# A change to a kernel

A Trainium2 kernel in raw Bass. Each change is traced through the code before it is run; then its result is given, and at the end why.

## The inputs

From the reference program:

~~~python
D_MODEL = 2048
BATCH = 1
SEQ = 128
DEPTH = 2
DEC_BATCH = 1
DEC_SEQ = 256
PAST_LEN = 128
GRID_W = 64
HEAD_DIM = 64
ATTN_W = D_MODEL // 2
N_HEADS = ATTN_W // HEAD_DIM
N_KV_HEADS = 4
GQA_GROUP = N_HEADS // N_KV_HEADS
KV_W = N_KV_HEADS * HEAD_DIM
POOL_W = D_MODEL // 4
POOL_WINDOWS = (2, 4, 8, 16)
POOL_GROUPS = len(POOL_WINDOWS)
POOL_GW = POOL_W // POOL_GROUPS
CONV_W = D_MODEL // 4
CONV_K = 31
MIX_W = ATTN_W + POOL_W + CONV_W
IN_W = ATTN_W + 2 * KV_W + POOL_W + 2 * CONV_W
WINDOW = 128
BLOCK = 128
D_FF = 4 * D_MODEL
ROPE_BASE = 10000.0
EPS = 1e-6
NEG = -1e30
kernel_name = 'hybrid_pool_swa_conformer_flow_step'
_drawn_inputs = setup_inputs
def setup_inputs(seed: int = 0) -> dict:
    key = jax.random.key(seed)
    ks = jax.random.split(key, 24)
    def nrm(k, shape, scale):
        return jax.random.normal(k, shape, jnp.float32) * scale
    return {
        'x_prompt': nrm(ks[0], (BATCH, SEQ, D_MODEL), 1.0),
        'x_sample': nrm(ks[1], (DEC_BATCH, DEC_SEQ, D_MODEL), 1.0),
        'cache_k': nrm(ks[2], (DEC_BATCH, DEPTH, PAST_LEN, N_KV_HEADS, HEAD_DIM), 1.0),
        'cache_v': nrm(ks[3], (DEC_BATCH, DEPTH, PAST_LEN, N_KV_HEADS, HEAD_DIM), 1.0),
        'c': nrm(ks[4], (DEC_BATCH, D_MODEL), 1.0),
        'c_ctx': nrm(ks[5], (D_MODEL,), 1.0),
        'w_ada': nrm(ks[6], (DEPTH, D_MODEL, 6 * D_MODEL), D_MODEL ** -0.5),
        'b_ada': nrm(ks[7], (DEPTH, 6 * D_MODEL), 0.02),
        'g_pre1': 1.0 + nrm(ks[8], (DEPTH, D_MODEL), 0.02),
        'g_post1': 1.0 + nrm(ks[9], (DEPTH, D_MODEL), 0.02),
        'g_pre2': 1.0 + nrm(ks[10], (DEPTH, D_MODEL), 0.02),
        'g_post2': 1.0 + nrm(ks[11], (DEPTH, D_MODEL), 0.02),
        'w_in': nrm(ks[12], (DEPTH, D_MODEL, IN_W), D_MODEL ** -0.5),
        'sink': nrm(ks[13], (DEPTH, N_HEADS), 0.5),
        'w_pool': nrm(ks[14], (DEPTH, POOL_GROUPS, POOL_GW, POOL_GW), POOL_GW ** -0.5),
        'pool_scale': 1.0 + nrm(ks[15], (DEPTH, POOL_W), 0.1),
        'conv_dw': nrm(ks[16], (DEPTH, CONV_K, CONV_W), CONV_K ** -0.5),
        'conv_b': nrm(ks[17], (DEPTH, CONV_W), 0.02),
        'conv_ln_g': 1.0 + nrm(ks[18], (DEPTH, CONV_W), 0.02),
        'conv_ln_b': nrm(ks[19], (DEPTH, CONV_W), 0.02),
        'w_conv_pw': nrm(ks[20], (DEPTH, CONV_W, CONV_W), CONV_W ** -0.5),
        'w_out': nrm(ks[21], (DEPTH, MIX_W, D_MODEL), MIX_W ** -0.5),
        'w_mlp1': nrm(ks[22], (DEPTH, D_MODEL, D_FF), D_MODEL ** -0.5),
        'w_mlp2': nrm(ks[23], (DEPTH, D_FF, D_MODEL), D_FF ** -0.5),
    }
def setup_inputs(seed=0):
    import zlib
    import numpy as np
    out = dict(_drawn_inputs(seed))
    spreads = {}
    factors = {'g_pre1': 2.946,
     'g_post1': 4.326,
     'g_pre2': 4.622,
     'g_post2': 4.843,
     'sink': 64.0,
     'conv_b': 7.116,
     'conv_ln_g': 8.0,
     'conv_ln_b': 8.0,
     'cache_k': 8.0,
     'cache_v': 8.0}
    for name, (base, spread) in spreads.items():
        noise = np.random.default_rng([zlib.crc32(name.encode()), seed]).standard_normal(out[name].shape)
        drawn = base * np.exp(spread * noise) if base else spread * noise
        out[name] = __import__('jax').numpy.asarray(drawn.astype(out[name].dtype))
    for name, factor in factors.items():
        out[name] = (out[name] * factor).astype(out[name].dtype)
    return out
~~~

## The kernel

This version passes the check below. Parts that the changes do not touch are left out, as marked.

~~~python
from contextlib import ExitStack
import concourse.bass as bass
from concourse import mybir
F32 = mybir.dt.float32
F32R = mybir.dt.float32r
ALU = mybir.AluOpType
ACT = mybir.ActivationFunctionType
AX_X = mybir.AxisListType.X
P = 128
D = 2048
DEPTH = 2
CTX, LAT = 128, 256
TOK = CTX + LAT
GROUPS = ((0, 0, CTX), (1, CTX, TOK))
DT = D // P
# ... lines 16 to 18 left out
TAPS = 31
CONV_UNITS = 26
# ... lines 21 to 26 left out
CHUNK = 8
CHUNKS = D_FF // P // CHUNK
NC = 512
TT = TOK // P
Q_IN, Q_OUT, Q_MLP = 0, 12, 20
Q_CHUNK = 8
Q_LAYER = Q_MLP + CHUNKS * Q_CHUNK
B_IN, B_MLP = 0, 12
# ... lines 35 to 49 left out
WIDE_BLOCKS = ({0: ((0, 20, 1), (1, 0, 2), (1, 1, 2)), 4: ((1, 8, 3), (1, 9, 3), (1, 10, 3))},
               {0: ((1, 20, 1),), 4: ()})
def half_of_quad(layer, lo, blocks=3):
    return {k: 2 * s + h for s in range(min(blocks, len(WIDE_BLOCKS[layer][lo]))) for h, k in enumerate(WIDE_QUADS[s])}
def blocks_of_chunk(layer, lo, blocks=3):
    return min(blocks, len(WIDE_BLOCKS[layer][lo]))
def turn_quad(layer, lo, blocks=3):
    n = blocks_of_chunk(layer, lo, blocks)
    return WIDE_TURNS[n - 1] if n else None
def turns_before(layer, lo, i):
    return i + (TURNS + layer * (LATE_TURNS + 1) + lo)
def wide_before(layer, lo, i, slot):
    return i * len(WIDE_BLOCKS[layer][lo]) + (ADA_WIDE * layer + 3 * lo * (1 - layer) + slot)
# ... lines 63 to 69 left out
BANK_ACC, BANK_ADA = 4, 7
# ... lines 71 to 78 left out
LAT_BANKS = ((0, 1), (2, 7), (4, 5), (6, 3))
# ... lines 80 to 84 left out
STEPS = [(pair, what) for pair in range(HEADS // 2) for what in range(3)]
LAST = len(STEPS)
AHEAD = 4
ADA_STEPS = 3 * (ADA_BLOCKS - ADA_MIX) // 2
ROW_CHUNKS = (256, 384, 512, 896)
def taps_at(u):
    done = [min(4 * TAPS, -(-4 * TAPS * max(v, 0) // CONV_UNITS)) for v in (u, u + 1)]
# ... lines 92 to 98 left out
        self.engine, self.sem, self.n = engine, sem, 0
# ... lines 100 to 107 left out
def backbone(nc, x_prompt, x_sample, cache_k, cache_v, c, c_ctx, w_ada, b_ada, g_pre1, g_post1, g_pre2,
# ... lines 109 to 111 left out
    with ctx:
# ... lines 113 to 130 left out
        h_hi = new("h_hi", [DT, TOK], F32R)
        h_lo = new("h_lo", [DT, TOK], F32R)
# ... lines 133 to 137 left out
        full = new("full", [DT, TOK])
        hid_hi = at("hid_hi", [CHUNK, TOK], F32R, t_at)
        hid_lo = at("hid_lo", [CHUNK, TOK], F32R, t_at + 4 * CHUNK * TOK)
# ... lines 141 to 179 left out
        rot = at("rot", [4, LAT], F32, t_off(prob_n))
        ck = at("ck", [256], F32, t_off(prob_n + 4 * LAT))
        k_out = at("k_out", [256], F32, t_off(prob_n + 4 * LAT + 256))
        cos_t = at("cos_t", [LAT], F32, t_off(2 * prob_n))
        sin_t = at("sin_t", [LAT], F32, t_off(2 * prob_n + LAT))
# ... lines 185 to 188 left out
        rot2 = at("rot2", [4, LAT], F32, t_off(o_pw))
# ... lines 190 to 220 left out
        ps = ctx.enter_context(nc.psum_tensor("ps", [P, 8, 512], F32))
        gate_rows = nc.dram_tensor("gate_rows", [2 * DEPTH, 2, D], F32).ap()
        def sems(names):
            return [sem(n) for n in names.split()]
        raw_landed = [sem(f"raw_landed{s}") for s in range(SLOTS)]
        ada_landed = [sem(f"ada_landed{s}") for s in range(SLOTS)]
        aside_landed = [sem(f"aside_landed{s}") for s in range(SLOTS)]
        hi_ready, lo_ready, unit_used, acc_free = sems("hi_ready lo_ready unit_used acc_free")
        acc_done, acc_added, side_done, side_free = sems("acc_done acc_added side_done side_free")
        f_done, f_added, f_squared, gates_turned, gates_copied, rows_stored, gates_landed, gate_done, coefs_ready = sems(
            "f_done f_added f_squared gates_turned gates_copied rows_stored gates_landed gate_done coefs_ready")
# ... lines 232 to 237 stand in the diff
        rows_landed, sinks_landed, consts_ready = sems("rows_landed sinks_landed consts_ready")
        prompt_landed, sample_landed = sems("prompt_landed sample_landed")
        rows_turned, cond_raw, cond_sig, cond_ready, x_turned, x_copied = sems(
            "rows_turned cond_raw cond_sig cond_ready x_turned x_copied")
        x_updated, full_ready, h_hi_ready, h_ready = sems("x_updated full_ready h_hi_ready h_ready")
        conv_w_landed, pads_ready, sig_ready, conv_ready, ln_sum, cen_ready, csq_ready, csq_used = sems(
            "conv_w_landed pads_ready sig_ready conv_ready ln_sum cen_ready csq_ready csq_used")
        glu_ready, edge_landed = sems("glu_ready edge_landed")
        masks_ready = sem("masks_ready")
        lnv_ready, lnstd_ready, ln_ready, silu_sig, conv_act, pw_ready, pw_hi, pw_done = sems(
            "lnv_ready lnstd_ready ln_ready silu_sig conv_act pw_ready pw_hi pw_done")
        pool_summed, pooled, pool_mm, pool_hi, pool_done = sems("pool_summed pooled pool_mm pool_hi pool_done")
        rope_landed, cachev_landed, kv_turned, v_ready, ck_turned, ck_taken, kd_ready, kv_out = sems(
            "rope_landed cachev_landed kv_turned v_ready ck_turned ck_taken kd_ready kv_out")
        s_ready, nb_ready, s_read, p_ready, rden_ready, pn_ready, t_ready, pt_ready, o_ready, o_taken, o_hi, o_done = sems(
            "s_ready nb_ready s_read p_ready rden_ready pn_ready t_ready pt_ready o_ready o_taken o_hi o_done")
        relu_ready, sqh_ready, hidh_ready, hid_ready, facc_zero = sems("relu_ready sqh_ready hidh_ready hid_ready facc_zero")
        y_stored, c_landed, c_turned = sems("y_stored c_landed c_turned")
        dve_chain, pool_chain = sems("dve_chain pool_chain")
        def quad(layer, phase):
            return layer * Q_LAYER + phase
        def blk(layer, phase):
            return layer * B_LAYER + phase
        def per_token(t, n, lo=0, hi=TOK):
            return t[:, lo:hi].unsqueeze(1).to_broadcast([P, n, hi - lo])
        def wide(w, j):
            return w[:, j % 4, :, :].rearrange("p a b -> p (a b)").rearrange("p (k n) -> p k n", k=2)
        def tokens(t):
            return slice(P * t, P * t + P)
        def ctx_turned(p, g):
            return 8 * (p - 1) + g + 1
# ... lines 269 to 277 stand in the diff
            def load_unit(j, q, src, skew=0):
                sp.wait_ge(lo_ready, 4 * q + (j - 3 + skew))
                sp.dma_start(raw[:, j % 4, :, :], src).then_inc(raw_landed[j % 4], 16)
            def load_wide(j, q, w, layer, row, col, wait=True):
                if wait:
# ... lines 283 to 290 left out
            def load_ada_late(b, j):
                sp.wait_ge(ada_used, wide_before(0, 4, 3, 2) * 8 + (4 * (ADA_BLOCKS + b) + j - 3))
                src = w_ada[1, 1024 * b + 2 * P * j:1024 * b + 2 * P * j + 2 * P, LATE_BLOCK * NC:LATE_BLOCK * NC + NC]
                sp.dma_start(wide(ada_raw, j), src.rearrange("(k p) n -> p k n", p=P)).then_inc(ada_landed[j], 16)
            def load_ada_wide(layer, lo, i, b, j):
                sp.wait_ge(ada_used, wide_before(layer, lo, i, 0) * 8 + (4 * (ADA_BLOCKS + b) + j - 3))
                of, begin, step = WIDE_BLOCKS[layer][lo][b // 2]
                src = w_ada[of, 1024 * (b % 2) + 2 * P * j:1024 * (b % 2) + 2 * P * j + 2 * P, bass.ds(i * (step * NC) + begin * NC, NC)]
# ... lines 299 to 301 left out
            def load_blocks(layer, w, q, col, ada, first_ada=False):
                for j in range(8):
                    load_unit(j, q, part(w, layer, 512 * (j % 4), col + UC * (j // 4)))
                    if ada is not None and j >= 4:
                        load_ada(0, ada, 0, j % 4)
                    elif ada is not None and not first_ada:
                        load_ada(0, ada - 2, 1, j)
# ... lines 309 to 399 left out
        def _(pool):
# ... lines 401 to 410 left out
            def ctx_lows(p):
                for g in range(4):
                    kts = slice(4 * g, 4 * g + 4)
# ... lines 414 to 417 left out
                    nc.gpsimd.tensor_tensor(h_lo[:, kts, tokens(0)], full[:, kts, tokens(0)], h_hi[:, kts, tokens(0)].bitcast(F32),
                                            ALU.subtract).then_inc(ctx_lo, 1)
            for layer in range(DEPTH):
                if layer == 0:
                    pool.wait_ge(h_ready, 8)
                else:
                    ctx_lows(2 * layer)
                    pool.wait_ge(ctx_lo, 4 * 2 * layer)
                    pool.wait_ge(norm_lo, 4 * 2 * layer)
# ... lines 427 to 443 left out
                pool.wait_ge(acc_free, blk(layer, 6))
# ... lines 445 to 470 left out
                done = layer * LAST
                def normalise(s):
                    n, k = (TOK if STEPS[s][1] else CTX), s % 2
                    pool.wait_ge(rden_ready, done + s + 1)
                    nc.gpsimd.tensor_tensor(prob[:, k, :, 0:n], prob[:, k, :, 0:n], rden[:, k, :].unsqueeze(2).to_broadcast([P, 2, n]),
                                            ALU.mult).then_inc(pn_ready, 1)
                def out_low(s):
                    pair, what = STEPS[s]
                    pool.wait_ge(o_hi, done + s + 1)
                    nc.gpsimd.tensor_tensor(h_lo[:, pair, tokens(what)], o_sb[:, s % 2, :], h_hi[:, pair, tokens(what)].bitcast(F32),
                                            ALU.subtract).then_inc(o_done, 1)
# ... lines 482 to 487 left out
                pool.wait_ge(ctx_lo, 4 * (2 * layer + 1))
                pool.wait_ge(norm_lo, 4 * (2 * layer + 1))
# ... lines 490 to 493 left out
        def _(act):
            def w_high(j, q, to=None):
                act.wait_ge(raw_landed[j % 4], 16 * (q + (j // 4 + 1)))
                dst = w_hi if to is None else to
                nc.scalar.activation(dst[:, j % 4, :, :], raw[:, j % 4, :, :], ACT.Copy).then_inc(hi_ready, 1)
# ... lines 499 to 527 left out
            def copy_out(pair, tile):
                nc.scalar.activation(z[:, bass.ds(tile, 2), :], ps[:, 2 * pair:2 * pair + 2, 0:TOK], ACT.Copy).then_inc(acc_free, 1)
            def two_out(tile):
                return {3: lambda: copy_out(0, tile), 7: lambda: copy_out(1, tile + 2)}
            def h_high(i):
                act.wait_ge(full_ready, i + 1)
                nc.scalar.activation(h_hi[:, 2 * i:2 * i + 2, :], full[:, 2 * i:2 * i + 2, :], ACT.Copy).then_inc(h_hi_ready, 1)
# ... lines 535 to 553 left out
            def modulate(kt, a, b, src, layer, k, shift):
                return nc.scalar.activation(full[:, kt, a:b], src, ACT.Identity, scale=coef[:, k, kt, a // P > 0:(a // P > 0) + 1],
                                            bias=mods[:, layer, shift + kt, a // P > 0:(a // P > 0) + 1])
            def modulate_ctx(p, g, *how):
                act.wait_ge(xt_ready, ctx_turned(p, g))
                for i in range(4):
                    last = modulate(4 * g + i, 0, CTX, ps[:, CTX_BANKS[g], P * i:P * i + P], *how)
                last.then_inc(full_act, 1)
            def modulate_lat(p, g, *how):
                act.wait_ge(xt_ready, lat_turned(p, g))
# ... lines 564 to 569 stand in the diff
            def high_lat(p, g):
                act.wait_ge(full_act, lat_full(p, g))
                act.wait_ge(full_dve, lat_full(p, g))
                nc.scalar.activation(h_hi[:, 4 * g:4 * g + 4, CTX:TOK], full[:, 4 * g:4 * g + 4, CTX:TOK], ACT.Copy).then_inc(norm_hi, 1)
            def close_stage(r, q, layer, k, shift):
                p, how = r + 1, (layer, k, shift)
# ... lines 576 to 582 left out
                square_x(r, 1)
                square_f(r, 3, 2)
                root_x(p, 1)
                root_f(r, 2)
                act.wait_ge(coefs_ready, 2 * r + 2)
                modulate_ctx(p, 0, *how)
# ... lines 589 to 597 stand in the diff
                act.wait_ge(unit_used, 4 * q + 4)
                w_high(3, q + 1)
                high_ctx(p, 2)
                modulate_lat(p, 2, *how)
                high_lat(p, 2)
                high_ctx(p, 3)
                modulate_lat(p, 3, *how)
                high_lat(p, 3)
# ... lines 606 to 623 left out
            for g in range(12):
                b, j = divmod(g, 4)
                act.wait_ge(x_turned, g + 1)
                nc.scalar.activation(full[:, 4 * j:4 * j + 4, P * b:P * b + P],
                                     ps[:, X_BANKS[g % 2], :].rearrange("p (t n) -> p t n", n=P), ACT.Copy).then_inc(x_copied, 1)
# ... lines 629 to 633 left out
            for layer in range(DEPTH):
# ... lines 635 to 642 left out
                else:
                    with act.Fori(0, 2) as i:
                        eight_units(quad(layer, Q_IN) + i * 2, two_out(i * 4 + CA0))
                act.wait_ge(acc_free, blk(layer, 4))
                nc.scalar.activation(z[:, CG0:CG0 + 4, :], z[:, CG0:CG0 + 4, :], ACT.Sigmoid).then_inc(sig_ready, 1)
                for k, tile in enumerate((PU0, K0, Q0)):
                    eight_units(quad(layer, Q_IN + 4) + k * 2, two_out(tile))
# ... lines 650 to 671 left out
                nc.scalar.activation(vt[:, 2, :], ps[:, 5, 0:256], ACT.Copy).then_inc(v_ready, 1)
                nc.scalar.activation(k_out[:, :], ps[:, 5, 256:512], ACT.Copy).then_inc(v_ready, 1)
                store_gates(2 * layer)
                for t in range(4):
                    act.wait_ge(pw_ready, 4 * layer + t + 1)
                    nc.scalar.activation(h_hi[:, 12 + t, :], ps[:, t, 0:TOK], ACT.Copy).then_inc(pw_hi, 1)
                done = layer * LAST
                def exps(s):
                    pair, what = STEPS[s]
                    n, k = (TOK if what else CTX), s % 2
                    act.wait_ge(nb_ready, done + s + 1)
                    if done + s >= 2:
                        act.wait_ge(t_ready, done + s - 1)
# ... lines 685 to 689 left out
                def out_high(s):
                    pair, what = STEPS[s]
                    act.wait_ge(o_taken, done + s + 1)
                    nc.scalar.activation(h_hi[:, pair, tokens(what)], o_sb[:, s % 2, :], ACT.Copy).then_inc(o_hi, 1)
                def side_copy(n, t):
                    if t < 2:
                        act.wait_ge(side_done, 8 * layer + 2 * n + t + 1)
                    else:
                        act.wait_ge(unit_used, 4 * (quad(layer, Q_OUT) + n) + 4)
# ... lines 699 to 701 left out
                    nc.scalar.activation(dst, ps[:, BANK_ACC + t, :], ACT.Copy).then_inc(side_free, 1)
# ... lines 703 to 724 left out
                def relu_out(pair, tile, ch, b):
                    hidden = ch * 4 + b
                    nc.scalar.activation(z[:, 16:18, :], ps[:, 2 * pair:2 * pair + 2, 0:TOK], ACT.Relu).then_inc(acc_free, 1)
                    act.wait_ge(acc_free, blk(layer, B_MLP + 1) + ch * B_CHUNK + b)
                    act.wait_ge(hid_ready, hidden + (32 * layer + 1))
                    nc.scalar.activation(z[:, 18:20, :], z[:, 16:18, :], ACT.Square).then_inc(sqh_ready, 1)
                    act.wait_ge(sqh_ready, hidden + (32 * layer + 1))
                    nc.scalar.activation(hid_hi[:, bass.ds(tile, 2), :], z[:, 18:20, :], ACT.Copy).then_inc(hidh_ready, 1)
# ... lines 733 to 746 left out
                act.wait_ge(hid_ready, 32 * (layer + 1) + 1)
# ... lines 748 to 755 left out
        def _(dve):
            chain = Chain(dve, dve_chain)
            nc.vector.memset(rden[:, 0, 1:2], 0.0).then_inc(hid_ready, 1)
            for i in range(TT):
                nc.vector.memset(row_sum[:, i // 2, i % 2:i % 2 + 1], 0.0).then_inc(acc_added, 1)
            def w_low(j, q, spare=False, skew=0):
                high, low = (e_hi, e_lo) if spare else (w_hi, w_lo)
                dve.wait_ge(hi_ready, 4 * q + (j + 1 + skew))
                nc.vector.tensor_tensor(low[:, j % 4, :, :], raw[:, j % 4, :, :], high[:, j % 4, :, :].bitcast(F32),
                                        ALU.subtract).then_inc(lo_ready, 1)
# ... lines 766 to 781 left out
            def products(block, b, j, mark0, turned, turns, slot):
                n, k0 = block * 2 + (ADA_BLOCKS + b), mark0 + 3 * (4 * b + j)
                begin = b % 2 == 0 and j == 0
# ... lines 785 to 816 left out
            def chunk_mods(layer, lo, i, n):
                for slot in range(n):
                    of, begin, step = WIDE_BLOCKS[layer][lo][slot]
                    block_mods(turns_before(layer, lo, i), n, slot, of, i * (4 * step) + 4 * begin)
            def eight_units(q, before=None, after=None, prefetch=8):
                for j in range(8):
# ... lines 823 to 826 left out
                    for f in (after or {}).get(j, ()):
# ... lines 828 to 866 left out
            def modulate(kt, a, b, src, layer, k, shift):
                return nc.vector.tensor_scalar(full[:, kt, a:b], src, coef[:, k, kt, a // P > 0:(a // P > 0) + 1],
                                               mods[:, layer, shift + kt, a // P > 0:(a // P > 0) + 1], ALU.mult, ALU.add)
            def modulate_ctx(p, g, *how):
                dve.wait_ge(xt_ready, ctx_turned(p, g))
                for i in range(4):
                    last = modulate(4 * g + i, 0, CTX, ps[:, CTX_BANKS[g], P * i:P * i + P], *how)
                last.then_inc(full_dve, 1)
            def modulate_lat(p, g, *how):
                dve.wait_ge(xt_ready, lat_turned(p, g))
# ... lines 877 to 882 stand in the diff
                nc.vector.tensor_tensor(h_lo[:, kts, CTX:TOK], full[:, kts, CTX:TOK], h_hi[:, kts, CTX:TOK].bitcast(F32),
                                        ALU.subtract).then_inc(norm_lo, 1)
            def last_quad(r, n):
                return quad(r // 2, Q_OUT + 4 if r % 2 == 0 else Q_MLP + (CHUNKS - 1) * Q_CHUNK + 4) + n
            def close_stage(r, before, layer, k, shift, q):
                p, how = r + 1, (layer, k, shift)
# ... lines 889 to 895 left out
                    sum_squares_x(r, t - 1)
                    sum_squares_f(r, t)
                    norm_x(p, t - 1)
                    update_x(r, t)
                dve.wait_ge(coefs_ready, 2 * r + 2)
# ... lines 901 to 909 stand in the diff
                for g in (2, 3):
                    modulate_lat(p, g, *how)
                    low_lat(p, g)
            def turned_gates(r, bank, col):
                dve.wait_ge(gates_turned, r + 1)
# ... lines 915 to 948 left out
            def rows_mods(n):
                tile = DT * (n % 2) + 4 * (n // 2)
                dve.wait_ge(ada_turned, 2 * n + 2)
                for b in range(2):
                    kts = slice(tile + 2 * b, tile + 2 * b + 2)
                    nc.vector.tensor_tensor(mods[:, 0, kts, :],
                                            ps[:, ADA_FIRST[n % 2], 4 * b:4 * b + 4].rearrange("p (t g) -> p t g", g=2),
                                            pb[:, 0, kts].unsqueeze(2).to_broadcast([P, 2, 2]), ALU.add).then_inc(mods_ready, 1)
            def first_rows(c):
                quad_kts = slice(4 * c, 4 * c + 4)
# ... lines 959 to 971 left out
                for i in (2 * c, 2 * c + 1):
                    kts = slice(2 * i, 2 * i + 2)
# ... lines 974 to 976 left out
                    nc.vector.tensor_tensor(h_lo[:, kts, :], full[:, kts, :], h_hi[:, kts, :].bitcast(F32),
                                            ALU.subtract).then_inc(h_ready, 1)
# ... lines 979 to 983 left out
            for layer in range(DEPTH):
# ... lines 985 to 1016 left out
                for i in range(3):
                    after = {j: [lambda c=c: tap(c) for c in taps_at(8 * i + j)] for j in range(8)}
# ... lines 1019 to 1028 left out
                def center():
                    dve.wait_ge(ln_sum, layer + 1)
                    chain.link(nc.vector.tensor_scalar(rstd[:, :], ps[:, BANK_SUM, 0:TOK], 1.0 / 512, None, ALU.mult))
                    nc.vector.tensor_tensor(act_in[:, :, :], conv[:, :, :], per_token(rstd, 4), ALU.subtract).then_inc(cen_ready, 1)
# ... lines 1033 to 1053 left out
                def pool_low():
                    for g in range(4):
                        dve.wait_ge(pool_hi, 4 * layer + g + 1)
                        nc.vector.scalar_tensor_tensor(out=h_lo[:, 8 + g, :], in0=ps[:, g, 0:TOK],
                                                       scalar=pa[:, layer, POOL_S + g:POOL_S + g + 1],
                                                       in1=h_hi[:, 8 + g, :].bitcast(F32), op0=ALU.mult, op1=ALU.subtract).then_inc(pool_done, 1)
# ... lines 1060 to 1082 left out
                after = {j: [lambda c=c: tap(c) for c in taps_at(24 + j)] for j in range(8)}
# ... lines 1084 to 1091 left out
                for t in range(4):
                    dve.wait_ge(pw_hi, 4 * layer + t + 1)
                    nc.vector.tensor_tensor(h_lo[:, 12 + t, :], ps[:, t, 0:TOK], h_hi[:, 12 + t, :].bitcast(F32), ALU.subtract).then_inc(pw_done, 1)
                dve.wait_ge(masks_ready, 2 * (layer + 1))
                done = layer * LAST
                def stats(s):
                    pair, what = STEPS[s]
                    k = s % 2
                    dve.wait_ge(s_ready, done + s + 1)
# ... lines 1101 to 1107 left out
                    nc.vector.tensor_tensor(sink_in[:, k, :], nbias[:, k, :], nsinks[:, layer, 2 * pair:2 * pair + 2], ALU.subtract).then_inc(nb_ready, 1)
                def denominator(s):
                    k = s % 2
                    dve.wait_ge(p_ready, done + s + 1)
                    chain.link(nc.vector.tensor_tensor(row_sum[:, k, :], row_sum[:, k, :], sink_e[:, k, :], ALU.add))
                    nc.vector.reciprocal(rden[:, k, :], row_sum[:, k, :]).then_inc(rden_ready, 1)
                def turned_out(s):
                    pair, what = STEPS[s]
                    dve.wait_ge(t_ready, done + s + 1)
# ... lines 1117 to 1121 left out
                def take_out(s):
                    dve.wait_ge(o_ready, done + s + 1)
                    if done + s >= 2:
                        dve.wait_ge(o_done, done + s - 1)
# ... lines 1126 to 1171 left out
                def hidden_low(tile, n):
                    dve.wait_ge(hidh_ready, n + 1)
                    nc.vector.tensor_tensor(hid_lo[:, bass.ds(tile, 2), :], z[:, 18:20, :], hid_hi[:, bass.ds(tile, 2), :].bitcast(F32),
                                            ALU.subtract).then_inc(hid_ready, 1)
                def ada_products(lo, i, b, j, mark0):
                    products(wide_before(layer, lo, i, 0), b, j, mark0, flipped, turns_before(layer, lo, i), b // 2)
                def add_acc(ch, n, t):
# ... lines 1179 to 1181 left out
                    if t < 2:
                        dve.wait_ge(acc_done, ch * 8 + (56 * layer + 2 * n + t + 1))
                    else:
                        dve.wait_ge(unit_used, ch * (4 * Q_CHUNK) + 4 * quad(layer, Q_MLP + 4 + n) + 4)
                    dve.wait_ge(acc_added, i + 3)
                    dst = facc[:, place(n), t, :]
                    nc.vector.tensor_tensor(dst, dst, ps[:, BANK_ACC + t, :], ALU.add).then_inc(acc_added, 1)
                last_layer = layer == DEPTH - 1
                def mlp_quad(lo, i, k, mark0, adds=None, blocks=3):
                    ch, halves = i + lo, half_of_quad(layer, lo, blocks)
                    with_products = k + 1 in halves
                    late = with_products and k >= 4
                    for j in range(4):
                        if k == 3 and j == 3:
                            hidden_low(2 * k, ch * 4 + (k + 32 * layer))
                        tail = blocks < 3 and k == 6 and not last_layer
                        if tail and j == 3:
                            early_units(ch * Q_CHUNK + quad(layer, Q_MLP + k + 2))
# ... lines 1200 to 1203 left out
                        w_low(j, ch * Q_CHUNK + quad(layer, Q_MLP + k + 1), blocks < 3 and k == 6 and j < 3,
                              TAIL_SKEW if tail and j == 3 else 0)
                        if k < 3 and j == 3:
                            hidden_low(2 * k, ch * 4 + (k + 32 * layer))
                        if with_products and not (late and j == 2):
                            ada_products(lo, i, halves[k + 1], j, mark0)
                        if k == turn_quad(layer, lo, blocks) and j == 3:
                            chunk_mods(layer, lo, i, blocks_of_chunk(layer, lo, blocks))
                r, ch = 2 * layer + 1, CHUNKS - 1
                for lo, hi in PARTS:
                    n0, marks_each = chain.n, 12 * len(half_of_quad(layer, lo))
                    with dve.Fori(0, hi - lo) as i:
                        for k in range(Q_CHUNK):
# ... lines 1217 to 1220 left out
                    chain.n = n0 + (hi - lo) * marks_each
# ... lines 1222 to 1228 left out
                for k in range(4):
                    mlp_quad(lo, ch - lo, k, n1, None, 2)
                    if k == 0:
                        turned_gates(r, BANK_ADA, 0)
                dve.wait_ge(acc_added, 84 * (layer + 1) + 3)
                for n in range(3):
# ... lines 1235 to 1237 left out
                    mlp_quad(lo, ch - lo, 4 + n, n1, add_n, 2)
# ... lines 1239 to 1241 left out
                if not last_layer:
                    close_stage(r, other_chunks, layer + 1, 0, SH1, quad(layer + 1, 0))
                else:
                    for t in range(TT):
                        add_f(r, 3, t, other_chunks)
                        gate_f(r, 3, t)
                        sum_squares_f(r, t)
                        update_x(r, t)
# ... lines 1250 to 1258 stand in the diff
                                                    start=begin and k == 0 and i == 0, stop=end and k == 3 and i == 2)
                last.then_inc(unit_used, 1)
            def unit_tok(j, q, kt, hi, lo, t, begin, end, bank=BANK_ACC, spare=False):
                high, low = (e_hi, e_lo) if spare else (w_hi, w_lo)
                for k in range(2):
                    for i, (v, w) in enumerate(((hi, high), (lo, high), (hi, low))):
                        last = nc.tensor.matmul(ps[:, bank + t, :], v[:, kt + k, tokens(t)], wide(w, j)[:, k, :],
                                                start=begin and k == 0 and i == 0, stop=end and k == 1 and i == 2)
                return last
            def unit_all(j, q, kt, hi, lo, free, done, bank=BANK_ACC):
                pe.wait_ge(lo_ready, 4 * q + (j + 1))
                for t in range(TT):
                    if j == 0:
                        free(t)
                    last = unit_tok(j, q, kt, hi, lo, t, j == 0, j == 3, bank)
                    if done and j == 3 and t < 2:
                        last.then_inc(done, 1)
                last.then_inc(unit_used, 1)
# ... lines 1277 to 1280 left out
            def close_stage(r, q, kt0, hi, lo, free, beside=None, before=None, begun=0):
                for n in range(3):
                    for j in range(0 if n else begun, 4):
                        if before:
                            before(n, j)
                        unit_all(j, q + n, kt0 + 2 * j, hi, lo, (lambda t, n=n: free(n, t)), f_done, F_BANKS[n])
                        if beside:
                            beside(n, j)
                for t in range(TT):
                    free(3, t)
                    for j in range(4):
                        if t == 0:
                            pe.wait_ge(lo_ready, 4 * (q + 3) + (j + 1) + (TAIL_SKEW if j == 3 and r < 2 * DEPTH - 1 else 0))
                        last = unit_tok(j, q + 3, kt0 + 2 * j, hi, lo, t, j == 0, j == 3, F_BANKS[3], j < 3)
# ... lines 1295 to 1297 left out
                        last.then_inc(f_done, 1)
            def keep_warm(n, bank):
                for i in range(n):
                    nc.tensor.matmul(ps[:, bank, P:2 * P], ident[:, :], cond_all[:, 0:P], start=True, stop=True)
            def turn_block(t, kt, bank, col):
                return nc.tensor.matmul(ps[:, bank, col:col + P], x[:, t, P * kt:P * kt + P], diag[:, t, :], start=True, stop=True)
            def turn_lat(t, g):
                for i in range(4):
                    last = turn_block(t, 4 * g + i, LAT_BANKS[g][i // 2], LAT * (i % 2) + P * (t - 1))
                return last
            def turn_x(p):
                pe.wait_ge(xn_ready, 3 * (p - 1) + 1)
                for g in range(4):
                    for i in range(4):
                        last = turn_block(0, 4 * g + i, CTX_BANKS[g], P * i)
                    last.then_inc(xt_ready, 1)
                pe.wait_ge(mods_ready, (TURNS, TURNS + ADA_WIDE - 1, TURNS + ADA_WIDE)[p - 1])
                pe.wait_ge(gates_copied, p)
                pe.wait_ge(xn_ready, 3 * (p - 1) + 2)
                turn_lat(1, 0)
                turn_lat(1, 1)
                keep_warm(FILL, LAT_BANKS[0][0])
# ... lines 1320 to 1331 stand in the diff
                batch = 0 if w < BATCHES[1][0] else 1
                first, n = BATCHES[batch]
                begin, end = w == first and v == 0, w == first + n - 1 and v == 3
                for u in (2 * v, 2 * v + 1):
                    pe.wait_ge(ada_landed[u % 4], 16 * (2 * w + u // 4 + 1 - ADA_ASIDE))
                if begin:
# ... lines 1338 to 1341 left out
                for u in (2 * v, 2 * v + 1):
                    for k in range(2):
                        g = 2 * (u % 2) + k
                        last = nc.tensor.matmul(ps[32 * g:32 * g + 32, BANK_ADA, :], cond_at(2 * u + k, w - first),
                                                wide(ada_raw, u)[:, k, :], start=begin, stop=end)
# ... lines 1347 to 1373 left out
            def turn_sums(blocks, n):
                pe.wait_ge(sums_folded, blocks + n)
                pe.wait_ge(mods_ready, blocks + TURNS)
                moving = cond[:, :, 2:2 + 2 * n].rearrange("p (t r) m -> p r t m", r=4)
                for r in range(4):
# ... lines 1379 to 1391 stand in the diff
                        after[j]()
            pe.wait_ge(consts_ready, 3)
            pe.wait_ge(c_landed, 32)
            nc.tensor.transpose(ps[:, BANK_SUM, 0:2 * DT], c_rows[0:2 * DT, :], ident[0:2 * DT, 0:2 * DT]).then_inc(c_turned, 1)
            pe.wait_ge(cond_ready, 1)
# ... lines 1397 to 1402 left out
            def turn_first_x(g):
                b, j = divmod(g, 4)
# ... lines 1405 to 1410 left out
            def unit_rows(u, part):
# ... lines 1412 to 1414 left out
                for k, t in ((part // 2, 2 * (part % 2)), (part // 2, 2 * (part % 2) + 1)):
                    for i, (w, v) in enumerate(((w_hi, h_hi), (w_hi, h_lo), (w_lo, h_hi))):
# ... lines 1417 to 1437 left out
            for u in range(PAIRS - 2, PAIRS):
                for part in range(4):
                    unit_rows(u, part)
            for layer in range(DEPTH):
                first = layer == 0
# ... lines 1443 to 1450 stand in the diff
                else:
                    two_blocks(quad(layer, Q_IN + 4), blk(layer, B_IN + 4), after={1: lambda: turn_sums(wide_before(0, 4, 3, 2), 1)})
                    with pe.Fori(1, 3) as i:
                        two_blocks(quad(layer, Q_IN + 4) + i * 2, blk(layer, B_IN + 4) + i * 2)
                def ln_sums():
# ... lines 1456 to 1468 left out
                two_blocks(quad(layer, Q_IN + 10), blk(layer, B_IN + 10), ADA_QKV // 2 + 3 if first else None,
                           after={2: turn_then_sums, 4: ln_squares})
# ... lines 1471 to 1479 left out
                for g in range(4):
                    pe.wait_ge(acc_free, blk(layer, B_MLP) - (1 if g < 2 else 0))
# ... lines 1482 to 1494 left out
                done = layer * LAST
                def scores(s):
                    pair, what = STEPS[s]
                    a, b = (TOK - LAT, 512) if what else (0, CTX)
                    if s:
                        pe.wait_ge(s_read, done + s)
                    for e in range(2):
                        half = slice(64 * e, 64 * e + 64)
                        last = nc.tensor.matmul(ps[:, e, 0:b - a], z[half, pair, P * what:P * what + P],
                                                kd[half, pair // 2, a:b], start=True, stop=True)
                    last.then_inc(s_ready, 1)
                def turn(s):
                    pair, what = STEPS[s]
                    pe.wait_ge(pn_ready, done + s + 1)
                    if done + s >= 1:
                        pe.wait_ge(pt_ready, done + s)
                    if done + s >= 2:
                        pe.wait_ge(o_taken, done + s - 1)
# ... lines 1513 to 1517 left out
                def mix(s):
                    pair, what = STEPS[s]
                    kv = pair // 2
                    blocks = (1, 2, 3) if what else (0,)
                    pe.wait_ge(pt_ready, done + min(s + 2, LAST))
                    if done + s >= 1:
                        pe.wait_ge(o_taken, done + s)
# ... lines 1525 to 1529 left out
                def side_piece(c):
# ... lines 1531 to 1536 left out
                    last = unit_tok(j, q, 8 + 2 * j, h_hi, h_lo, t, j == 0, j == 3)
# ... lines 1538 to 1541 left out
                def out_piece(c):
                    j, t = divmod(c - 48, TT)
                    q = quad(layer, Q_OUT + 4)
                    if t == 0:
                        pe.wait_ge(lo_ready, 4 * q + (j + 1))
                        pe.wait_ge(o_done, done + 6 * (j + 1))
                    if j == 0:
                        pe.wait_ge(side_free, 12 * layer + 9 + t + 1)
                    last = unit_tok(j, q, 2 * j, h_hi, h_lo, t, j == 0, False)
# ... lines 1551 to 1554 left out
                def step(i):
# ... lines 1556 to 1558 left out
                    ada = first and i < ADA_STEPS
                    if i < LAST:
                        scores(i)
                        any_piece(2 * i + AHEAD)
                        if ada:
# ... lines 1564 to 1568 left out
                    if i < LAST + 2:
# ... lines 1570 to 1572 left out
                        if ada and what == 0:
# ... lines 1574 to 1586 left out
                    step(i)
                def out_before(n, j):
                    if n == 0:
                        pe.wait_ge(o_done, done + LAST)
                def out_taken(n, t):
                    if n > 1:
# ... lines 1593 to 1623 stand in the diff
                    if k == 0:
                        pe.wait_ge(mods_ready, TURNS + (wide_before(0, 4, 3, 0) if layer == 0 else ADA_WIDE + 4))
                        turn_gates(r, 3, BANK_ADA, 0)
                    if k == 1:
                        pe.wait_ge(gates_copied, r + 1)
                def last_hidden(n, j):
                    if n == 0:
                        pe.wait_ge(hid_ready, 32 * (layer + 1) - 3 + j + 1)
                def last_taken(n, t):
                    if n == 0:
                        pe.wait_ge(acc_added, 84 * (layer + 1) + t + 1)
                    elif n > 1:
                        pe.wait_ge(f_added, 12 * r + 3 * (n - 2) + t + 1)
                def last_beside(n, j):
                    if 4 + n == turn_quad(layer, lo, 2) and j == 2:
                        turn_sums(wide_before(layer, lo, ch - lo, 0), blocks_of_chunk(layer, lo, 2))
                close_stage(r, quad(layer, Q_MLP) + ch * Q_CHUNK + 4, 0, hid_hi, hid_lo, last_taken, last_beside, last_hidden)
# ... lines 1641 to 1645 left out
_OUTS = [(1, CTX, D), (1, LAT, D), (1, DEPTH, CTX, KV_HEADS, HD), (1, DEPTH, CTX, KV_HEADS, HD)]
def shape_tables():
# ... lines 1648 to 1650 left out
    token = np.arange(LAT)
    pos = np.stack([token // grid_w, token % grid_w]).astype(np.float32)
    cos, sin = np.empty((P, LAT), np.float32), np.empty((P, LAT), np.float32)
# ... lines 1654 to 1658 left out
    for g, w in enumerate(POOL_WINDOWS):
        for s, length in enumerate((CTX, LAT)):
# ... lines 1661 to 1680 left out
~~~

## The check

Each version is built for the chip and then run in the instruction-level simulator with its race detector on. The run must end, and the outputs must be finite and agree with the reference within bounds. A version can fail by a data race, a semaphore race, a deadlock, NaN or inf, wrong values, a read of memory that it has not written, or a refusal by the build. The simulator fills memory that was never written with NaN and refuses most reads of bytes that still belong to an earlier tile.

## Change 1, to the kernel above

~~~diff
--- before.py
+++ after.py
@@ -232,6 +232,7 @@
         sum_f_ready, std_f_ready, x_squared, sum_x_ready, std_x_ready, xn_ready = sems(
             "sum_f_ready std_f_ready x_squared sum_x_ready std_x_ready xn_ready")
         xt_ready, full_act, full_dve, norm_hi, norm_lo, ctx_hi, ctx_lo = sems("xt_ready full_act full_dve norm_hi norm_lo ctx_hi ctx_lo")
+        first_full, first_hi, first_lo = sems("first_full first_hi first_lo")
         x0_squared, x0_var, x0_std, x0_ready = sems("x0_squared x0_var x0_std x0_ready")
         ada_used, ada_copied, ada_turned, mods_ready, sums_flipped, sums_folded = sems(
             "ada_used ada_copied ada_turned mods_ready sums_flipped sums_folded")
@@ -269,9 +270,9 @@
         def lat_turned(p, g):
             return 8 * (p - 1) + 4 + g + 1
         def ctx_full(p, g):
-            return 6 * (p - 1) + g // 2 + 1
+            return 6 * (p - 1) + (1 if g < 2 else 3)
         def lat_full(p, g):
-            return 6 * (p - 1) + 2 + g + 1
+            return 6 * (p - 1) + (3 + g if g else 2)
         block = ctx.enter_context(nc.Block())
         @block.sync
         def _(sp):
@@ -564,6 +565,15 @@
                 for i in range(2):
                     last = modulate(4 * g + i, CTX, TOK, ps[:, LAT_BANKS[g][0], LAT * i:LAT * i + LAT], *how)
                 last.then_inc(full_act, 1)
+            def first_lat(p, *how):
+                act.wait_ge(xt_ready, lat_turned(p, 0))
+                modulate(0, CTX, TOK, ps[:, LAT_BANKS[0][0], 0:LAT], *how).then_inc(first_full, 1)
+                act.wait_ge(first_full, 2 * p)
+                nc.scalar.activation(h_hi[:, 0:2, CTX:TOK], full[:, 0:2, CTX:TOK], ACT.Copy).then_inc(first_hi, 1)
+                modulate(2, CTX, TOK, ps[:, LAT_BANKS[0][1], 0:LAT], *how).then_inc(full_act, 1)
+                act.wait_ge(full_act, lat_full(p, 0))
+                act.wait_ge(full_dve, lat_full(p, 0))
+                nc.scalar.activation(h_hi[:, 2:4, CTX:TOK], full[:, 2:4, CTX:TOK], ACT.Copy).then_inc(norm_hi, 1)
             def high_ctx(p, g):
                 act.wait_ge(full_dve if g % 2 else full_act, ctx_full(p, g))
                 nc.scalar.activation(h_hi[:, 4 * g:4 * g + 4, 0:CTX], full[:, 4 * g:4 * g + 4, 0:CTX], ACT.Copy).then_inc(ctx_hi, 1)
@@ -589,9 +599,8 @@
                 square_x(r, 2)
                 high_ctx(p, 0)
                 root_x(p, 2)
+                first_lat(p, *how)
                 modulate_ctx(p, 2, *how)
-                modulate_lat(p, 0, *how)
-                high_lat(p, 0)
                 high_ctx(p, 1)
                 modulate_lat(p, 1, *how)
                 high_lat(p, 1)
@@ -877,6 +886,14 @@
                 for i in range(2):
                     last = modulate(4 * g + 2 + i, CTX, TOK, ps[:, LAT_BANKS[g][1], LAT * i:LAT * i + LAT], *how)
                 last.then_inc(full_dve, 1)
+            def first_lat(p, *how):
+                dve.wait_ge(xt_ready, lat_turned(p, 0))
+                modulate(1, CTX, TOK, ps[:, LAT_BANKS[0][0], LAT:2 * LAT], *how).then_inc(first_full, 1)
+                modulate(3, CTX, TOK, ps[:, LAT_BANKS[0][1], LAT:2 * LAT], *how).then_inc(full_dve, 1)
+                for kts, ready, count, done in ((slice(0, 2), first_hi, p, first_lo), (slice(2, 4), norm_hi, 4 * p - 3, norm_lo)):
+                    dve.wait_ge(ready, count)
+                    nc.vector.tensor_tensor(h_lo[:, kts, CTX:TOK], full[:, kts, CTX:TOK], h_hi[:, kts, CTX:TOK].bitcast(F32),
+                                            ALU.subtract).then_inc(done, 1)
             def low_lat(p, g):
                 dve.wait_ge(norm_hi, 4 * (p - 1) + g + 1)
                 kts = slice(4 * g, 4 * g + 4)
@@ -901,9 +918,8 @@
                 modulate_ctx(p, 1, *how)
                 sum_squares_x(r, 2)
                 norm_x(p, 2)
+                first_lat(p, *how)
                 modulate_ctx(p, 3, *how)
-                modulate_lat(p, 0, *how)
-                low_lat(p, 0)
                 modulate_lat(p, 1, *how)
                 low_lat(p, 1)
                 w_low(3, q)
@@ -1250,9 +1266,11 @@
                     dve.wait_ge(x_updated, 36)
         @block.tensor
         def _(pe):
-            def unit(j, q, pair, kt, hi, lo, begin, end):
+            def unit(j, q, pair, kt, hi, lo, begin, end, second_half=None):
                 pe.wait_ge(lo_ready, 4 * q + (j + 1))
                 for k in range(4):
+                    if k == 2 and second_half:
+                        second_half()
                     for t in range(2):
                         for i, (w, v) in enumerate(((w_hi, hi), (w_hi, lo), (w_lo, hi))):
                             last = nc.tensor.matmul(ps[:, 2 * pair + t, 0:TOK], w[:, j % 4, k, P * t:P * t + P], v[:, kt + k, :],
@@ -1320,12 +1338,19 @@
                 pe.wait_ge(xn_ready, 3 * (p - 1) + 3)
                 turn_lat(2, 0).then_inc(xt_ready, 1)
                 turn_lat(2, 1).then_inc(xt_ready, 1)
+            def turn_rest(p):
                 for g in (2, 3):
                     pe.wait_ge(full_act, ctx_full(p, 2 * g - 4))
                     pe.wait_ge(full_dve, ctx_full(p, 2 * g - 3))
                     turn_lat(1, g)
                     turn_lat(2, g).then_inc(xt_ready, 1)
             def h_wait(p, j):
+                if j == 0:
+                    pe.wait_ge(ctx_lo, 4 * (p - 1) + 1)
+                    pe.wait_ge(full_act, lat_full(p, 0))
+                    pe.wait_ge(full_dve, lat_full(p, 0))
+                    pe.wait_ge(first_lo, p)
+                    return
                 pe.wait_ge(ctx_lo, 4 * (p - 1) + j + 1)
                 pe.wait_ge(norm_lo, 4 * (p - 1) + j + 1)
             def ada_pair(w, v):
@@ -1379,13 +1404,13 @@
                     last = nc.tensor.matmul(ps[32 * r:32 * r + 32, BANK_ADA, MOD:MOD + 8 * n], fold[:, :], moving[:, r, :, :],
                                             start=True, stop=True)
                 last.then_inc(ada_turned, 1)
-            def two_blocks(q, b, ada=None, ready=None, after=None):
+            def two_blocks(q, b, ada=None, ready=None, after=None, second_half=None):
                 for j in range(8):
                     if j % 4 == 0 and not (isinstance(b, int) and b + j // 4 <= 1):
                         pe.wait_ge(acc_free, b + (j // 4 - 1))
                     if ready and j < 4:
                         ready(j)
-                    unit(j, q, j // 4, 4 * (j % 4), h_hi, h_lo, j % 4 == 0, j % 4 == 3)
+                    unit(j, q, j // 4, 4 * (j % 4), h_hi, h_lo, j % 4 == 0, j % 4 == 3, second_half if j == 0 else None)
                     if ada is not None and j % 2:
                         ada_pair(ada, j // 2)
                     if after and j in after:
@@ -1443,8 +1468,9 @@
                 if first:
                     two_blocks(2, 2, ADA_CU // 2)
                 else:
-                    with pe.Fori(0, 2) as i:
-                        two_blocks(quad(layer, Q_IN) + i * 2, blk(layer, B_IN) + i * 2, None, lambda j: h_wait(2 * layer, j))
+                    two_blocks(quad(layer, Q_IN), blk(layer, B_IN), None, lambda j: h_wait(2 * layer, j),
+                               {0: lambda: turn_rest(2 * layer)}, lambda: pe.wait_ge(norm_lo, 4 * (2 * layer - 1) + 1))
+                    two_blocks(quad(layer, Q_IN + 2), blk(layer, B_IN + 2))
                 if first:
                     for i in range(3):
                         two_blocks(Q_IN + 4 + 2 * i, B_IN + 4 + 2 * i, ADA_QKV // 2 + i)
@@ -1593,31 +1619,37 @@
                         pe.wait_ge(f_added, 24 * layer + 3 * (n - 2) + t + 1)
                 close_stage(2 * layer, quad(layer, Q_OUT + 4), 0, h_hi, h_lo, out_taken, before=out_before, begun=3)
                 turn_x(2 * layer + 1)
-                def mlp_up(lo, i, k, blocks=3):
+                def mlp_up(lo, i, k, blocks=3, opening=False):
                     ch = i + lo
                     q, b = ch * Q_CHUNK + quad(layer, Q_MLP + k), ch * B_CHUNK + blk(layer, B_MLP)
                     for j in range(4):
                         if j == 0:
                             pe.wait_ge(acc_free, b + (k - 1))
-                        if k == 0:
+                        if opening:
                             h_wait(2 * layer + 1, j)
-                        unit(j, q, k % 2, 4 * j, h_hi, h_lo, j == 0, j == 3)
+                        unit(j, q, k % 2, 4 * j, h_hi, h_lo, j == 0, j == 3,
+                             (lambda: pe.wait_ge(norm_lo, 4 * (2 * layer) + 1)) if opening and j == 0 else None)
+                        if opening and j == 0:
+                            turn_rest(2 * layer + 1)
                         if k == turn_quad(layer, lo, blocks) and j == 2:
                             turn_sums(wide_before(layer, lo, i, 0), blocks_of_chunk(layer, lo, blocks))
+                def mlp_chunk(lo, i, opening=False):
+                    ch = i + lo
+                    for k in range(4):
+                        mlp_up(lo, i, k, opening=opening and k == 0)
+                    for n in range(4):
+                        q, k = ch * Q_CHUNK + quad(layer, Q_MLP + 4 + n), 4 + n
+                        for j in range(4):
+                            if n == 0:
+                                pe.wait_ge(hid_ready, ch * 4 + (32 * layer + 1 + j + 1))
+                            unit_all(j, q, 2 * j, hid_hi, hid_lo,
+                                     lambda t: pe.wait_ge(acc_added, ch * 12 + (84 * layer + 3 * n + t + 1)), acc_done)
+                            if k == turn_quad(layer, lo) and j == 2:
+                                turn_sums(wide_before(layer, lo, i, 0), blocks_of_chunk(layer, lo))
+                mlp_chunk(0, 0, True)
                 for lo, hi in PARTS:
-                    with pe.Fori(0, hi - lo) as i:
-                        ch = i + lo
-                        for k in range(4):
-                            mlp_up(lo, i, k)
-                        for n in range(4):
-                            q, k = ch * Q_CHUNK + quad(layer, Q_MLP + 4 + n), 4 + n
-                            for j in range(4):
-                                if n == 0:
-                                    pe.wait_ge(hid_ready, ch * 4 + (32 * layer + 1 + j + 1))
-                                unit_all(j, q, 2 * j, hid_hi, hid_lo,
-                                         lambda t: pe.wait_ge(acc_added, ch * 12 + (84 * layer + 3 * n + t + 1)), acc_done)
-                                if k == turn_quad(layer, lo) and j == 2:
-                                    turn_sums(wide_before(layer, lo, i, 0), blocks_of_chunk(layer, lo))
+                    with pe.Fori(0 if lo else 1, hi - lo) as i:
+                        mlp_chunk(lo, i)
                 ch, r = CHUNKS - 1, 2 * layer + 1
                 for k in range(4):
                     mlp_up(lo, ch - lo, k, 2)
~~~

### Trace

1. Hunks in order.
- New semaphores `first_full`, `first_hi`, `first_lo`.
- `ctx_full`/`lat_full` are renumbered; they index `full_act` and `full_dve`.
- ACT gains `first_lat`: PSUM banks `LAT_BANKS[0]` = (0, 1), `full`/`h_hi` tiles 0 to 3, and semaphores `first_full`, `first_hi`, `full_act`, `norm_hi`.
- ACT `close_stage` calls it before `modulate_ctx(p, 2)`; the old lat 0 calls go.
- DVE gains `first_lat`: the same banks, `full` tiles 1 and 3, `h_lo` tiles 0 to 3, and `first_lo`, `norm_lo`. Its `close_stage` changes in the same way.
- PE `unit` gains `second_half`, called at k = 2.
- `turn_x` is split, with the g = 2, 3 turns now in `turn_rest`; `h_wait` has a j = 0 form.
- `two_blocks` passes the callback; layer 1's `Fori(0, 2)` becomes two calls.
- `mlp_up`/`mlp_chunk`: chunk 0 is peeled and the loop starts at 1 when `lo` is 0.

2. Do the counts match the new order? ACT's `full_act` increments per p: ctx 0 gives 1, `first_lat` 2, ctx 2 gives 3, lat 1 to 3 give 4, 5, 6. DVE's `full_dve`: ctx 1 gives 1, `first_lat` 2, ctx 3 gives 3, then 4, 5, 6. `ctx_full` returns 1 or 3, and `lat_full` gives 2 for g = 0 and 3+g otherwise, so 4, 5, 6. Base 6(p-1) holds for p = 1, 2, 3. They agree.

3. Are the new semaphores balanced? `first_full` gets one from ACT (tile 0) and one from DVE (tile 1), so 2p needs both engines of this p. Neither engine can be one p ahead, since p+1 starts only after `xt_ready` from PE work that waited `first_lo` p. `first_hi` and `first_lo` rise once per p. `norm_hi` in `first_lat` reaches 4(p-1)+1 = 4p-3, which is DVE's count. No ambiguous wait appears.

4. SBUF data of `first_lat`. ACT's copy of `full[:, 0:2, CTX:TOK]` follows `act.wait_ge(first_full, 2 * p)`, so tiles 0 and 1 are written. The copy of tiles 2:4 follows both `lat_full(p, 0)` waits. DVE's subtractions follow `first_hi` and then `norm_hi`. Every producer is covered, including DVE's own tiles, whose completion comes back through ACT's wait.

5. Does PE read `h_hi`/`h_lo` too early? At j = 0, k = 0, 1 read tiles 0 and 1: `ctx_lo` covers the context columns, `first_lo` p the sample columns. Before k = 2, `second_half` waits `norm_lo`: for layer 1, 4(2·1-1)+1 = 5 with p = 2, right; for the MLP, 4(2·layer)+1 with p = 2·layer+1, right. Later j keep the old waits. The unit writes banks 0 and 1, and `full_act`/`full_dve` at `lat_full(p, 0)` plus `first_lo` show that all four modulations have read them. This closes.

6. Can `turn_rest` after unit 0 deadlock? It waits for `ctx_full` values 1 and 3. ACT reaches `modulate_ctx(p, 2)` and DVE `modulate_ctx(p, 3)` after `first_lat`, which needs only lat 0 turned, and that is still in `turn_x`. Lat 1 is turned there as well. Unit 1 needs `norm_lo` +2, from lat 1, available. DVE's `w_low(3, q)` comes after lat 1 and before lat 2, so unit 3 gets its weights. Lat 2 and lat 3 get `xt_ready` from `turn_rest`, which precedes unit 1 on the queue. No cycle appears in the printed lines; Pool's waits inside `ctx_lows` are partly left out.

7. Bank reuse. `turn_rest` writes (4, 5) and (6, 3), while unit 0 writes 0 and 1. Bank 3 is next used by unit j = 4, after j = 3 waited `norm_lo` +4, so lat 3 has been read. In the MLP, k = 1 also follows that wait. This closes.

8. The unrolled loops. Layer 1's second call has q+2, b+2, waits `acc_free` b+1 at j = 0, as i = 1 did. The peeled chunk uses i = 0 with `lo` = 0, then `Fori(1, hi)` continues with `ch = i + lo`. An existing `pe.Fori(1, 3)` shows that a nonzero start is taken as the index. `h_wait` being absent in later chunks is harmless, because `h_hi` and `h_lo` do not change between chunks. `PARTS` itself is left out.

9. Which PSUM banks do ACT and DVE read together? In the general form, ACT reads `LAT_BANKS[g][0]` for both tiles and DVE `LAT_BANKS[g][1]`, disjoint banks. In `first_lat`, ACT reads `ps[:, LAT_BANKS[0][0], 0:LAT]`, bank 0 columns 0 to 255, while DVE reads `ps[:, LAT_BANKS[0][0], LAT:2 * LAT]`, bank 0 columns 256 to 511. All 128 partitions are in both.

10. Does anything order those two? ACT's only new wait before its read is `act.wait_ge(xt_ready, lat_turned(p, 0))`, and DVE's is the same wait on the same value. The meeting on `first_full` comes after both reads. For p = 1, both wait for `xt_ready` 5. That increment comes from `turn_lat(2, 0)`, which follows the `xn_ready` that closes `norm_x(p, 2)`; DVE has then nothing between but this wait, and ACT's preceding `root_x(p, 2)` fed that norm. So both are released almost at the same instant, and each streams 256 columns from bank 0.

11. Is read against read harmless? The Trainium skill's PSUM page says that ScalarE and VectorE in one bank and one 32-partition quadrant at once raise `PSUM_COLLISION`, reads against reads and disjoint columns included, and that colliding readers mostly get wrong data. Disjoint columns do not help; the rule is to guard by bank and quadrant.

12. Bank 1 has the same gap. ACT's `modulate(2, ...)` reads bank 1 columns 0 to 255 after `first_full` 2p and a copy; DVE's `modulate(3, ...)` reads columns 256 to 511 right after its tile 1. `first_full` covers tile 1 only, so tile 3's read is not ordered against tile 2's. Overlap is less likely there, but nothing excludes it.

13. Operands. DVE's `tensor_scalar` has one PSUM input and per-partition SBUF scalars, and ACT's Identity takes scale and bias pointers, as the existing helpers do. Both are legal.

14. Weighing. The counts, the SBUF ordering, the PE waits and the peeled loops close. The one fault found is the unordered ACT and DVE access to bank 0 in `first_lat`, first met at p = 1 in layer 0, with bank 1 a weaker second. The forecast is a PSUM bank conflict, reported as a race. The doubt left is whether the detector counts two reads of disjoint columns; if it does not, nothing else found would make the version fail.

Verdict before the run: it fails with a data race (chance of passing: 32 in 100).

### Result

The version failed with a data race.

~~~text
PsumBankConflict: PSUM bank conflict (core 0): Activation READ(ps) and the earlier DVE READ(ps) both use PSUM bank 0, partitions 0-31, and nothing orders them: the earlier instruction is DVE instruction #625 and engine Activation is only synchronized with DVE instructions through #624.
Prior Instruction I-6738 : DVE TensorScalarPtr wait:S[xt_ready]>=5 out=[dt.float32@full_55_set+512:[[6144, 128], [1, 256]]] in=[dt.float32@ps_set+256:[[4096, 128], [1, 256]], dt.float32@coef_79_set+67:[[128, 128], [1, 1]], dt.float32@mods_70_set+99:[[384, 128], [1, 1]]] op0=AluOpType.mult reverse0=False op1=AluOpType.add reverse1=False apply_transpose=False is_tensor_scalar_addr=False is_scalar_tensor_tensor=False is_tensor_tensor_scan=False negate_second_output=False  update:S[first_full]++1
Current Instruction I-4094 : ACT Activation wait:S[xt_ready]>=5 out=[dt.float32@full_55_set+128:[[6144, 128], [1, 256]]] in=[dt.float32@ps_set:[[4096, 128], [1, 256]], dt.float32@mods_70_set+97:[[384, 128], [1, 1]], dt.float32@coef_79_set+65:[[128, 128], [1, 1]], 0] func=ActivationFunctionType.Identity  update:S[first_full]++1
~~~

## Trying a fix

Steps 9 and 10 found it: DVE #625 reads tile 1 at ps+256, ACT reads tile 0 at ps, both bank 0 behind `xt_ready` 5. Step 12 names bank 1's twin. Each engine needs its own bank; placing the turned tiles so needs no added wait and clears both.

~~~diff
--- before.py
+++ after.py
@@ -571,5 +571,5 @@
                 act.wait_ge(first_full, 2 * p)
                 nc.scalar.activation(h_hi[:, 0:2, CTX:TOK], full[:, 0:2, CTX:TOK], ACT.Copy).then_inc(first_hi, 1)
-                modulate(2, CTX, TOK, ps[:, LAT_BANKS[0][1], 0:LAT], *how).then_inc(full_act, 1)
+                modulate(2, CTX, TOK, ps[:, LAT_BANKS[0][0], LAT:2 * LAT], *how).then_inc(full_act, 1)
                 act.wait_ge(full_act, lat_full(p, 0))
                 act.wait_ge(full_dve, lat_full(p, 0))
@@ -889,5 +889,5 @@
             def first_lat(p, *how):
                 dve.wait_ge(xt_ready, lat_turned(p, 0))
-                modulate(1, CTX, TOK, ps[:, LAT_BANKS[0][0], LAT:2 * LAT], *how).then_inc(first_full, 1)
+                modulate(1, CTX, TOK, ps[:, LAT_BANKS[0][1], 0:LAT], *how).then_inc(first_full, 1)
                 modulate(3, CTX, TOK, ps[:, LAT_BANKS[0][1], LAT:2 * LAT], *how).then_inc(full_dve, 1)
                 for kts, ready, count, done in ((slice(0, 2), first_hi, p, first_lo), (slice(2, 4), norm_hi, 4 * p - 3, norm_lo)):
@@ -1322,5 +1322,6 @@
             def turn_lat(t, g):
                 for i in range(4):
-                    last = turn_block(t, 4 * g + i, LAT_BANKS[g][i // 2], LAT * (i % 2) + P * (t - 1))
+                    b, c = (i // 2, i % 2) if g else (i % 2, i // 2)
+                    last = turn_block(t, 4 * g + i, LAT_BANKS[g][b], LAT * c + P * (t - 1))
                 return last
             def turn_x(p):
~~~

For group 0, tiles 0 and 2 now sit in bank 0, read only by ACT, and tiles 1 and 3 in bank 1, read only by DVE. `keep_warm` still touches only columns 128 to 255 of bank 0, which `turn_lat(2, 0)` rewrites for tile 0. No count changes. The remaining risk is a second fault behind the first: a semaphore wait that the new order makes ambiguous, or a reader of the old placement in a left-out line. Neither appears in print. Chance of passing: 83 in 100.

The patched version passed the check.

The run confirms that the separate banks clear the reported conflict and that no second fault shows in the simulator; the patched version was not run on a chip. The patch cures the fault without an added wait, and it gives up no part of `first_lat` or of the peeled loops. That bank 1's pair would also have been reported is not proven, since no run tested it alone. The printed lines show no other place to mend.

## Why change 1 failed

The rule is that ScalarE and VectorE may not access one bank and quadrant at once unless something orders them, two reads of disjoint columns included. The message applies it, and the Trainium skill's PSUM page states it. Before the change, `modulate_lat` gave ACT `LAT_BANKS[g][0]` and DVE `LAT_BANKS[g][1]`, and that split protected these reads.

A chip would be harmed if the reads overlap: that page measures a hardware error and mostly wrong data for colliding ScalarE and VectorE reads.

The trace in hindsight. The forecast of the trace was right. Step 9 decided it by setting the two bank 0 reads side by side, and steps 10 and 11 closed the ordering and the rule. The result settles step 14's doubt: the detector does count two reads of disjoint columns. Step 12's second fault, in bank 1, is real by the code but not named by the message; the patched version lacks it. Step 6 rested partly on Pool's left-out lines, and step 8 on `PARTS`, which is left out; the pass of the patched version bears both out in the simulator.

To carry over. When a change splits PSUM evacuation between ScalarE and VectorE more finely, list which bank each engine reads between their common waits; disjoint columns of one bank in a shared 32-partition quadrant, even for two reads, still need an order, or the accesses must go to separate banks or quadrants.
